# A change to a kernel

A Trainium2 kernel in raw Bass. Each change is traced through the code before it is run; then its result is given, and at the end why.

## The inputs

From the reference program:

~~~python
D_MODEL = 2048
BATCH = 1
SEQ = 256
DEPTH = 1
N_HEADS = 16
QK_NOPE_DIM = 128
ROPE_DIM = 64
V_HEAD_DIM = 128
Q_LORA_RANK = 512
KV_LORA_RANK = 512
MLA_WIDTH = N_HEADS * V_HEAD_DIM
CONV_WIDTH = D_MODEL
CONV_K = 3
ROPE_THETA = 10000.0
RMS_EPS = 1e-6
BLOCK_Q = 128
IN_SPLIT = [
    Q_LORA_RANK,
    KV_LORA_RANK,
    ROPE_DIM,
    MLA_WIDTH,
    CONV_WIDTH,
    CONV_WIDTH,
    CONV_WIDTH,
    CONV_WIDTH,
    D_MODEL,
    D_MODEL,
]
IN_TOTAL = sum(IN_SPLIT)
CHUNK = 64
N_META = 16
Q_BLOCK = 128
N_BRANCH = 2
BRANCH_WIDTH = D_MODEL // 2
HD_A = 128
H_A = BRANCH_WIDTH // HD_A
KV_A = H_A // 2
ROT_A = HD_A // 4
H_IDX = D_MODEL // 128
D_IDX = 64
ROT_IDX = D_IDX // 4
TOPK_MAX = 256
DK_B = 128
H_B = BRANCH_WIDTH // DK_B
DV_B = BRANCH_WIDTH // H_B
ROPE_THETA_2 = 500000.0
EPS = 1e-6
N_IN = sum(SPLIT_SIZES)
_drawn_inputs = setup_inputs
def setup_inputs(seed=0):
    out = dict(first_inputs(seed))
    for name, value in second_inputs(seed + 1).items():
        if name != "x":
            out[name + "_2"] = value
    return out
def setup_inputs(seed=0):
    import zlib
    import numpy as np
    out = dict(_drawn_inputs(seed))
    spreads = {}
    factors = {'q_a_norm_g': 8.0,
     'kv_a_norm_g': 8.0,
     'post_norm_g': 3.682,
     'hgrn_lb_logits_2': 8.0,
     'norm_g_2': 5.945,
     'q_norm_g_2': 8.0,
     'k_norm_g_2': 8.0,
     'idx_k_norm_g_2': 8.0,
     'hgrn_out_norm_g_2': 8.0}
    for name, (base, spread) in spreads.items():
        noise = np.random.default_rng([zlib.crc32(name.encode()), seed]).standard_normal(out[name].shape)
        drawn = base * np.exp(spread * noise) if base else spread * noise
        out[name] = __import__('jax').numpy.asarray(drawn.astype(out[name].dtype))
    for name, factor in factors.items():
        out[name] = (out[name] * factor).astype(out[name].dtype)
    return out
~~~

## The kernel

This version passes the check below. Parts that the changes do not touch are left out, as marked.

~~~python
from collections import deque
from contextlib import ExitStack
import numpy as np
import concourse.bass as bass
from concourse import mybir
F32 = mybir.dt.float32
F32R = mybir.dt.float32r
I32 = mybir.dt.int32
U8 = mybir.dt.uint8
ALU = mybir.AluOpType
ACT = mybir.ActivationFunctionType
AX = mybir.AxisListType.X
P = 128
D = 2048
KT = D // P
S = 256
NMETA = 16
T = S + NMETA
EPS = 1e-6
NEG = -1e30
H1, DN, RD, DV, LORA = 16, 128, 64, 128, 512
# ... lines 22 to 26 left out
HA, KVA, HI, DI, HB = 8, 4, 16, 64, 8
# ... lines 28 to 35 left out
CONSTS = {}
def _constants():
    p = np.arange(P)
    parts, at = [], 0
# ... lines 40 to 70 left out
    def rope(group, half):
# ... lines 72 to 74 left out
        on = (o < 2 * half)[:, None]
# ... lines 76 to 86 left out
LEVELS = (1, 2, 4, 8, 16, 32, 64)
# ... lines 88 to 97 left out
        self.eng, self.own, self.count, self.seen = eng, own, 0, {}
    def wait_ge(self, sem, value):
        if sem is not None and self.seen.get(sem.name, 0) < value:
            self.eng.wait_ge(sem, value)
            self.seen[sem.name] = value
# ... lines 103 to 108 left out
        self.kind, self.args, self.of, self.raised = kind, args, of, {}
# ... lines 110 to 115 left out
        self.sem, self.count, self.steps, self.done, self.split, self.used = sem, {}, [], {}, {}, {}
    def add(self, kind, *args, marks="", dma="", **of):
        s = Step(kind, args, of)
        for names, by in ((marks, 1), (dma, 16)):
            for name in names.split():
                self.count[name] = self.count.get(name, 0) + by
                s.raised.setdefault(name, []).append((self.sem(name), self.count[name]))
        self.steps.append(s)
        return s
# ... lines 125 to 127 left out
        self.ring, self.slot, self.after = ring, slot, after
# ... lines 129 to 136 left out
        after, self.ended[j] = self.ended[j], None
# ... lines 138 to 149 left out
COLS = lambda m: slice(m * P, (m + 1) * P)
# ... lines 151 to 156 left out
    ph = {}
    def put(name, *args, **kw):
        ph[name] = Phase(name, *args, **kw)
# ... lines 160 to 198 left out
def plan_work(sem):
    plan = Plan(sem)
    add, done = plan.add, plan.done
    ph = phases()
    units = plan.units = units_of(ph)
    banks, side, scratch, heads = Ring(5), Ring(3), Ring(5), Ring(3)
    stats, prob, prob_t, prob_m = Ring(6), Ring(2), Ring(2), Ring(2)
# ... lines 206 to 214 left out
    def split():
# ... lines 216 to 242 left out
    def run(p, evac):
        out = {}
        for i in range(p.first, p.end):
            split_to(i + LEAD)
            u = units[i]
            for m, tile in enumerate(u.tiles):
                if u.k0 == 0:
                    out[m] = banks.take()
                last = m == len(u.tiles) - 1
                s = add("tile", i, m, bank=out[m], marks="proj" if u.last else "used" if last else "")
                if last:
                    plan.used[i] = s["proj" if u.last else "used"]
                for d in deferred:
                    d[0] -= 1
                for d in [d for d in deferred if d[0] <= 0]:
                    deferred.remove(d)
                    d[1]()
                if u.last:
                    out[m].ends(evac(u.g, m, out[m].slot, s["proj"]))
            if not (p.hold and i == p.end - 1):
                split_to(i + N_SPLIT)
            if (i - p.first) % p.period == p.period - 1:
                pump()
    def row_factor(what, squares, wait=1, head=None):
# ... lines 267 to 281 left out
        done[what] = s["rf_out"]
    def rope(kind, k, ready, tables, rows=P):
        dup = kind in ("kr", "ki")
# ... lines 285 to 292 left out
        done[kind, k] = st["rope_out"]
    def rope_later(kind, k, ready, tables, rest=0):
# ... lines 295 to 311 left out
    def x_lo(k):
        done["h", k] = add("x_lo", k, marks="op_lo", hi=done["h_hi", k])["op_lo"]
    def x_tile(k):
        b, sc = side.take(), scratch.take() if k else None
        s = add("x_tile", k, marks="xt_t x_T op_hi sq" + (" sq_acc" if k else ""), bank=b, scratch=sc)
# ... lines 317 to 334 left out
    def constants():
# ... lines 336 to 369 left out
    pending.append(constants())
    pending.append(vectors())
    def latent(which):
        def evac(g, m, pb, got):
            sc = scratch.take() if m else None
            s = add("latent", which, m, marks="evac sq" + (" sq_acc" if m else ""), pb=pb, got=got, scratch=sc)
# ... lines 376 to 378 left out
                done["lat_" + which, m] = add("latent_split", which, m, marks="op_hi op_lo", x=s["evac"])["op_lo"]
            later(split_latent)
            if m == 3:
# ... lines 382 to 388 stand in the diff
    def evac_q(g, m, pb, got):
        if m < 2:
            s = add("q_nope", 2 * g + m, marks="evac", pb=pb, got=got)
            done["q", 2 * g + m] = s["evac"]
        else:
            s = add("q_rope", g, marks="evac", pb=pb, got=got)
            pending.append(rope_later("qr", g, s["evac"], "rope1", 1))
# ... lines 396 to 421 left out
    conv_free = {m: [done_key for done_key in ("x_sq", "x_kept", ("h", KT - 1))] for m in range(4)}
# ... lines 423 to 428 left out
    def cgate(j):
        def evac(g, m, pb, got):
            sc = scratch.take()
            s = add("cgate", j, m, marks="evac tap0", pb=pb, got=got, scratch=sc, gate=done["cin", m],
                    free=list(conv_free[m]))
# ... lines 434 to 468 left out
    pending.extend(attention1(h) for h in range(H1))
    for j in range(4):
        for name, evac in (("cin", cin), ("cgate", cgate), ("bgate", bgate), ("zconv", zconv)):
            run(ph[f"{name}{j}"], evac(j))
    if pending or active:
        drain()
    def sigmoid_to(name, free=()):
        def evac(g, m, pb, got):
            k = 4 * g + m
            sc = scratch.take()
            s = add("gate", name, k, marks="evac gate", pb=pb, got=got, scratch=sc, free=list(free))
            sc.ends(s["gate"])
# ... lines 481 to 487 stand in the diff
        return done["yc", k]
    flush()
    run(ph["oconv"], evac_oc)
    done["oc_used"] = plan.used[ph["oconv"].end - 1]
    def silu_times(name, ring, y, free, wait=0):
# ... lines 493 to 530 left out
        sc = scratch.take() if 0 < k < KT - 1 else last_head if k else None
# ... lines 532 to 540 left out
        sc, sc2 = scratch.take(), scratch.take()
# ... lines 542 to 561 left out
        sc, sq = done["x1_sq", k]
# ... lines 563 to 576 left out
        sc = scratch.take()
# ... lines 578 to 588 left out
        sc, sq = done["x1_sq", KT - 1]
# ... lines 590 to 687 left out
    def attention2(h):
# ... lines 689 to 694 left out
        pt, b, b2, pm = prob_t.take(), side.take(), side.take(), prob_m.take()
# ... lines 696 to 709 left out
        sc = scratch.take()
# ... lines 711 to 718 left out
        sc = scratch.take()
# ... lines 720 to 761 left out
        hd.ends(s["o_norm"])
        done["o", h] = s["o_norm"]
# ... lines 764 to 769 stand in the diff
    run(ph["ki"], evac_ki)
    run(ph["ka"], evac_ka)
    run(ph["va"], token_major("va"))
    run(ph["qa2"], evac_qa2)
    width[0] = 2
    run(ph["fb"], evac_fb)
    run(ph["ib"], token_major("ib"))
    run(ph["qb"], evac_qb)
# ... lines 778 to 785 left out
        for half in range(2):
# ... lines 787 to 796 left out
    run(ph["za"], silu_times("ya", gate_ring, "attn2", "mg_used", wait=2))
# ... lines 798 to 830 left out
KEYS = (NMETA + P, T)
PART = ((0, KEYS[0]), (KEYS[0], KEYS[0] + KEYS[1]))
# ... lines 833 to 840 left out
class Memory:
    def __init__(self, nc, ctx, a):
        def sb(name, shape, dt=F32):
# ... lines 844 to 852 left out
        self.rope1 = sb("rope1", [P, 2, S])
        self.fac = sb("factor", [P, 3, T])
        self.small = sb("small", [P, 256])
        self.scratch = [sb(f"scratch{i}", [P, T])[:, :] for i in range(5)]
# ... lines 857 to 859 left out
        self.proj, self.side = psum[:5], psum[5:]
        self.stats = [sb(f"stats{i}", [P, 8])[:, :] for i in range(6)]
        self.kr1 = sb("kr1", [P, S])[:, :]
# ... lines 863 to 868 left out
        self.Q1, self.QR, self.K1 = r(0, 16, H1, S), r(16, 8, H1 // 2, S), r(24, 16, H1, S)
        self.V1, self.G1 = r(40, 16, 2, D), r(56, 16, KT, S)
        self.LAT = self.V1[:, 0, :].rearrange("p (k n) -> p k n", k=8)
        self.OUT1, self.GM, self.XR = r(40, 16, KT, S), self.K1, r(24, 16, KT, S)
# ... lines 873 to 878 stand in the diff
        self.lb, self.oml, self.lbx, self.mx = s2[:, 0:8], s2[:, 8:16], s2[:, 16:32], s2[:, 32:40]
        self.acc_m, self.rkv_col, self.q_gain = s2[:, 40:56], s2[:, 56:58], s2[:, 58:59]
        self.wiT = small3[:, :]
        self.R, self.RR, self.RQ = self.fac[:, 0, 0:S], self.fac[:, 1, 0:S], self.fac[:, 2, 0:S]
        self.F2 = self.fac[:, 1, :]
        self.F2M = self.F2[:, NMETA:T]
        self.QI, self.KI = r(0, 8, 8, S), r(8, 2, T)
        self.KA, self.QA, self.VA = r(9.25, 4.25, KVA, T), r(13.5, 8, HA, S), r(21.5, 6, 3, 512)
        self.FB, self.IB, self.QB = r(27.5, 8.5, HB, T), r(36, 12, 3, 1024), r(48, 8, HB, S)
        self.GA, self.GB = r(56, 16, KT, S), r(29, 16, KT, S)
# ... lines 889 to 895 stand in the diff
        self.x_dram = nc.dram_tensor("x_kept", [P, KT * S], F32, kind="Internal").ap()
        self.x1_dram = nc.dram_tensor("x1_kept", [P, KT * S], F32, kind="Internal").ap()
        self.weights = {n: a[n] for n in ("w_in", "w_q_b", "w_kv_b", "w_o_conv", "w_o_mla", "w_out")}
        self.weights |= {"w_in_2": a["w_in_2"][0], "w_branch_a": a["w_branch_2"][0, 0],
                         "w_branch_b": a["w_branch_2"][0, 1], "w_out_2": a["w_out_2"][0]}
    def region(self, kb0, kb, *shape):
        n = int(np.prod(shape))
        assert n <= 256 * kb
        at = int(kb0 * 256)
        ap = self.arena[:, at:at + n]
        if len(shape) == 1:
            return ap
        if len(shape) == 2:
            return ap.rearrange("p (a b) -> p a b", a=shape[0])
        return ap.rearrange("p (a b c) -> p a b c", a=shape[0], b=shape[1])
    def c(self, name):
        lo, hi = CONSTS[name]
# ... lines 913 to 927 left out
    def out_of(self, u, m, bank):
        kind = u.tiles[m][0]
        return self.proj[bank][:, 0:u.phase.n if kind == "f" else 512 if u.phase.name == "wout2" else S]
    def rope_of(self, kind, k):
        c = self.c
        if kind == "kr":
            return self.kr1, c("rot_k1"), self.rope1[:, 0, :], self.rope1[:, 1, :], c("dup64"), P
        if kind == "qr":
            return self.QR[:, k, :], c("rot_q1"), self.rope1[:, 0, :], self.rope1[:, 1, :], None, P
        if kind == "ki":
            return self.KI, c("rot_i"), c("cos_i"), c("sin_i"), c("dup64"), DI
        if kind == "qi":
            return self.QI[:, k, :], c("rot_i1"), c("cos_i")[:, NMETA:T], c("sin_i")[:, NMETA:T], None, P
# ... lines 941 to 946 stand in the diff
        if what == "rq":
            return self.acc_a, LORA, S, P, None, None
        if what == "rkv":
            return self.acc_b, LORA, S, P, None, self.rkv_col
        if what == "rm":
            return self.acc_m, D, NMETA, P, None, None
# ... lines 953 to 956 left out
        if what == "ki":
            return self.heads[head.slot], DI, T, DI, None, None
        if what == "ka":
            return self.heads[head.slot], P, T, P, None, None
# ... lines 961 to 968 left out
def sync_engine(nc, m, a, plan, S_):
# ... lines 970 to 974 left out
    def load(s):
        i, = s.args
        u = plan.units[i]
        sp.wait_ge(*s.of["free"])
# ... lines 979 to 983 left out
    def load_rows(s):
        dma(m.pos_i, a["positions"]).then_inc(S_("ld_pos"), 16)
        sp.wait_ge(*s.of["zero"])
        for name, src, n in (("post", rows(a["post_norm_g"]), 16), ("norm2", rows(a["norm_g_2"][0]), 16),
# ... lines 988 to 992 left out
            dma(m.rows_in[ROWS[name]:ROWS[name] + n, 0:src.shape[1]], src).then_inc(S_("ld_rows"), 16)
        dma(m.x_meta[0:NMETA, :], a["meta_tokens_2"]).then_inc(S_("ld_meta"), 16)
    def load_x_again(s):
        sp.wait_ge(*plan.done["mg_z"])
        sp.wait_ge(*plan.done["x_kept"])
# ... lines 998 to 1001 left out
    def load_late(s):
        sp.wait_ge(*plan.done["mg", KT - 1])
        dma(m.late, a["const_f"][:, L0:CONSTS["late"][1]]).then_inc(S_("ld_late"), 16)
        dma(m.lvl_in, a["const_lvl"]).then_inc(S_("ld_lvl"), 16)
    def load_x1_back(s):
        sp.wait_ge(*plan.done["x1_kept"])
        sp.wait_ge(*plan.done["mg2_z"])
        dma(m.xT2.rearrange("p k n -> p (k n)"), m.x1_dram).then_inc(S_("ld_x1back"), 16)
    def out2(s):
        g, blk = s.args
        sp.wait_ge(*s["evac"])
        w = slice(g * 512, (g + 1) * 512)
        dma(a["out"][0, blk * P:(blk + 1) * P, w], m.OT[:, blk, w]).then_inc(S_("ld_out"), 16)
    def end(s):
        sp.wait_ge(*s.of["stored"])
    does = dict(load_pre=load_pre, load=load, load_con=load_con, load_rows=load_rows, load_x_again=load_x_again,
                x1_keep=x1_keep, load_late=load_late, load_x1_back=load_x1_back, out2=out2, end=end)
    for s in plan.steps:
        if s.kind in does:
            does[s.kind](s)
def tensor_engine(nc, m, plan, S_):
    pe, done = Stream(nc.tensor, None), plan.done
# ... lines 1024 to 1026 left out
    def mm(dst, lhsT, rhs, start=True, stop=True):
        return nc.tensor.matmul(dst, lhsT, rhs, start=start, stop=stop, skip_group_check=True)
# ... lines 1029 to 1034 left out
    def tile(s):
        i, t = s.args
        u, slot = plan.units[i], i % N_SPLIT
# ... lines 1038 to 1044 left out
        kind, j = u.tiles[t][0], int(u.tiles[t][1])
        for k in range(u.nk):
            kt = u.k0 + k
            operand_ready(u.phase.operand, kt)
            x_hi, x_lo = m.operand(u.phase.operand, kt)
            first, last = kt == 0, kt == u.phase.ktiles - 1
            if kind == "f":
                inst = mm(dst, hi_w[:, k, COLS(j)], x_hi, first, False)
                inst = mm(dst, hi_w[:, k, COLS(j)], x_lo, False, False)
                inst = mm(dst, lo_w[:, k, COLS(j)], x_hi, False, last)
            else:
# ... lines 1056 to 1058 left out
                inst = mm(to, x_hi[:, COLS(j)], w_hi, first, False)
                inst = mm(to, x_lo[:, COLS(j)], w_hi, False, False)
                inst = mm(to, x_hi[:, COLS(j)], w_lo, False, last)
        if u.last:
            inst.then_inc(S_("proj"), 1)
        elif t == len(u.tiles) - 1:
            inst.then_inc(S_("used"), 1)
    def constants(s):
        pe.wait_ge(*done["con"])
    def pre_cols(s):
        bank = s.of["bank"]
# ... lines 1070 to 1073 left out
    def x_tile(s):
        k, = s.args
        bank = s.of["bank"]
# ... lines 1077 to 1081 left out
        turn(b[:, P:S], m.x_in[:, 1, COLS(k)], ident).then_inc(S_("xt_t"), 1)
    def row_sum(s):
# ... lines 1084 to 1088 left out
        for mark in s.of["squares"]:
            pe.wait_ge(*mark)
        for j, lo in enumerate(starts):
            inst = mm(b[0:w, j:j + 1], squares[0:rows, lo:lo + w], ones[0:rows, 0:1], True, more is None)
            if more is not None:
                inst = mm(b[0:w, j:j + 1], more[0:rows, lo:lo + w], ones[0:rows, 0:1], False, True)
        inst.then_inc(S_("rf_sum"), 1)
    def row_spread(s):
# ... lines 1097 to 1102 left out
        at = 0
        for lo in starts:
            new = lo + w - at
            inst = mm(b[:, at:at + new], ones[0:w, :], squares[0:w, at:at + new])
            at += new
        inst.then_inc(S_("rf_row"), 1)
    def cols(s):
        bank = s.of["bank"]
# ... lines 1111 to 1113 left out
    def angle(s):
        bank = s.of["bank"]
        pe.wait_ge(*done["pos_f"])
        pe.wait_ge(*bank.after)
        mm(m.side[bank.slot][:, 0:S], ones[0:1, :], m.pos_f).then_inc(S_("ang_t"), 1)
    def meta_turn(s):
        bank = s.of["bank"]
# ... lines 1121 to 1123 left out
        for k in range(KT):
            inst = turn(b[:, k * NMETA:(k + 1) * NMETA], m.x_meta[0:NMETA, COLS(k)], ident[0:NMETA, 0:NMETA])
        inst.then_inc(S_("meta_t"), 1)
    def rope(s):
        x, rot, cos, sin, dup, rows = m.rope_of(*s.args)
        w = x.shape[1]
# ... lines 1130 to 1134 left out
        mm(m.side[b.slot][:, 0:w], rot[0:rows, :], x[0:rows, :]).then_inc(S_("rope_rot"), 1)
        if dup is not None:
            b = s.of["dup"]
            pe.wait_ge(*b.after)
# ... lines 1139 to 1146 stand in the diff
        pe.wait_ge(*done["qr", h // 2])
        pe.wait_ge(*done["k", h])
        pe.wait_ge(*done["kr", 0])
        mm(b[:, 0:P], m.Q1[:, h, 0:P], m.K1[:, h, 0:P], True, False)
        mm(b[:, 0:P], qr[:, 0:P], kr[:, 0:P], False, True)
        mm(b[:, P:3 * P], m.Q1[:, h, P:S], m.K1[:, h, :], True, False)
        mm(b[:, P:3 * P], qr[:, P:S], kr, False, True).then_inc(S_("at_score"), 1)
# ... lines 1154 to 1160 left out
    def mix1(s):
# ... lines 1162 to 1167 left out
        mm(b[:, P:S], m.V1[:, 1, COLS(h)], pt[:, S:384], False, True).then_inc(S_("at_mix"), 1)
    def ki_turn(s):
# ... lines 1170 to 1173 left out
        turn(b[:, P:S], m.KI[:, NMETA + P:T], ident).then_inc(S_("ki_t"), 1)
    def qa_sum(s):
# ... lines 1176 to 1178 left out
        mm(b[:, 0:1], f[:, 0:P], ones[:, 0:1])
        mm(b[:, 1:2], f[:, P:S], ones[:, 0:1]).then_inc(S_("rf_sum"), 1)
    def tok_turn(s):
        b, x = m.side[s.of["bank"].slot], m.scratch[s.of["scratch"].slot]
        pe.wait_ge(*s.of["bank"].after)
        pe.wait_ge(*s.of["x"])
        turn(b[:, 0:P], x[:, NMETA:NMETA + P], ident)
        turn(b[:, P:S], x[:, NMETA + P:T], ident)
# ... lines 1187 to 1198 stand in the diff
        g, b = h // 2, m.side[s.of["bank"].slot]
        pe.wait_ge(*s.of["bank"].after)
        pe.wait_ge(*done["qa", h])
        pe.wait_ge(*done["ka", g])
        for blk, (lo, hi) in enumerate(PART):
            inst = mm(b[:, lo:hi], m.QA[:, h, COLS(blk)], m.KA[:, g, 0:KEYS[blk]])
        inst.then_inc(S_("at_score"), 1)
    def turn2(s):
        b, b2, p = m.side[s.of["bank"].slot], m.side[s.of["bank2"].slot], m.prob[s.of["prob"].slot]
        pe.wait_ge(*s.of["bank"].after)
        pe.wait_ge(*s.of["bank2"].after)
        pe.wait_ge(*s.of["soft"])
        lo0, lo1 = PART[0][0] + NMETA, PART[1][0] + NMETA
        for j, lo in enumerate((lo0, lo1, lo1 + P)):
            turn(b[:, COLS(j)], p[:, lo:lo + P], ident)
        for blk in range(2):
            inst = turn(b2[0:NMETA, COLS(blk)], p[:, PART[blk][0]:PART[blk][0] + NMETA], ident)
        inst.then_inc(S_("at_turn"), 1)
    def mix2(s):
        h, = s.args
        g, b = h // 2, m.side[s.of["bank"].slot]
        pt, pm = m.prob_t[s.of["prob_t"].slot], m.prob_m[s.of["prob_m"].slot]
        pe.wait_ge(*s.of["bank"].after)
        pe.wait_ge(*s.of["turned"])
# ... lines 1223 to 1229 stand in the diff
        b = m.side[s.of["bank"].slot]
        pe.wait_ge(*s.of["bank"].after)
        pe.wait_ge(S_("rec_k"), pr + 1)
        pe.wait_ge(*done["qb", 2 * pr + 1])
        for j in range(4):
            inst = mm(b[:, COLS(j)], m.kK[:, COLS(j)], q[:, COLS(j)])
        inst.then_inc(S_("rec_t"), 1)
    def rec_level(s):
        pr, li = s.args
        h = LEVELS[li]
        b, half = m.side[s.of["bank"].slot], P // 2
# ... lines 1241 to 1244 left out
        for j in range(4):
            inst = mm(b[:, j * half:(j + 1) * half], m.kL[:, COLS(j)], right(m.qL[:, COLS(j)]))
        inst.then_inc(S_("rec_t"), 1)
# ... lines 1248 to 1253 left out
    def rec_state(s):
# ... lines 1255 to 1257 left out
        pe.wait_ge(*done["kM"])
        pe.wait_ge(*s.of["kd"])
# ... lines 1260 to 1266 stand in the diff
        pr, = s.args
        b = m.side[s.of["bank"].slot]
# ... lines 1269 to 1272 left out
        for j in range(2):
            w = COLS(2 * pr + j)
            for blk in range(2):
                x = slice(j * S + blk * P, j * S + (blk + 1) * P)
                mm(b[:, x], m.IB[:, 1 + blk, w], m.A[:, x], True, False)
                inst = mm(b[:, x], m.St[:, blk * S + j * P:blk * S + (j + 1) * P], m.qL[:, x], False, True)
        inst.then_inc(S_("rec_o"), 1)
    def meta_keys(s):
        half, = s.args
# ... lines 1282 to 1284 left out
        for j in range(4):
            h = 4 * half + j
            inst = turn(b[0:NMETA, COLS(j)], m.kL[:, h * NMETA:(h + 1) * NMETA], ident)
        inst.then_inc(S_("km_t"), 1)
# ... lines 1289 to 1295 left out
    does = dict(tile=tile, constants=constants, pre_cols=pre_cols, x_tile=x_tile, row_sum=row_sum, row_spread=row_spread,
# ... lines 1297 to 1301 left out
        if s.kind in does:
            does[s.kind](s)
def scalar_engine(nc, m, a, plan, S_):
    sc, done, act = Stream(nc.scalar, S_("act_own")), plan.done, nc.scalar.activation
# ... lines 1306 to 1310 left out
    def split(s):
        i, = s.args
        u, r, slot = plan.units[i], i % N_RAW, i % N_SPLIT
        sc.wait_ge(*plan.split[i, "raw"])
        sc.wait_ge(*s.of["free"])
        for src, dst in parts_of(u, m.raw[:, r, 0:u.size], m.whi[:, slot, 0:u.size]):
            act(dst, src, ACT.Copy).then_inc(S_("w_hi"), 1)
    def constants(s):
        sc.wait_ge(*done["con"])
    def x_tile(s):
        k, = s.args
        sc.wait_ge(*s["x_T"])
        sc.wait_ge(*done["pre_cols"])
        act(m.hb_hi[:, k, :], m.xT[:, k, :], ACT.Copy, scale=m.col("pre", k)).then_inc(S_("op_hi"), 1)
# ... lines 1325 to 1332 left out
    def sine(s):
        which, = s.args
        sc.wait_ge(*s["sine_arg"])
        act(m.rope1[:, which, :], m.rope1[:, which, :], ACT.Sin).then_inc(S_("sines"), 1)
# ... lines 1337 to 1339 left out
    def meta_turn(s):
        sc.wait_ge(*s["meta_t"])
        sc.wait_ge(*done["pos_read"])
        act(m.metaT, m.side[s.of["bank"].slot][:, 0:KT * NMETA], ACT.Copy).then_inc(S_("meta_T"), 1)
    def latent(s):
# ... lines 1345 to 1358 left out
    def v(s):
        g, blk = s.args
# ... lines 1361 to 1367 left out
        for i, (lo, hi) in enumerate(parts):
# ... lines 1369 to 1393 left out
    def conv_split(s):
# ... lines 1395 to 1398 left out
        act(m.ob_hi[:, k, 0:S], m.u_t[:, t, :], ACT.Copy).then_inc(S_("op_hi"), 1)
# ... lines 1400 to 1412 left out
    def z_split(s):
# ... lines 1414 to 1416 left out
        sc.wait_ge(*s.of["free"])
        act(m.operand(name, k)[0], y[:, k, :], ACT.Copy).then_inc(S_("op_hi"), 1)
    def merge_split(s):
# ... lines 1420 to 1422 left out
        sc.wait_ge(*s.of["free"])
        act(m.operand(name, k)[0], y[:, k, :], ACT.Copy).then_inc(S_("op_hi"), 1)
    def out1(s):
        k, = s.args
        ps, use = m.proj[s.of["pb"]][:, 0:S], s.of["scratch"]
        sc.wait_ge(*s.of["got"])
        if use is not None:
            sc.wait_ge(*use.after)
        dst = m.acc_a if k == 0 else m.heads[use.slot][:, 0:S] if k == KT - 1 else m.scratch[use.slot][:, 0:S]
        act(dst, ps, ACT.Square).then_inc(S_("sq"), 1)
        sc.wait_ge(*done["attn", H1 - 1])
        act(m.OUT1[:, k, :], ps, ACT.Copy, scale=m.col("post", k)).then_inc(S_("evac_act"), 1)
    def meta_scale(s):
        use = s.of["scratch2"]
        sc.wait_ge(*done["meta_T"])
        sc.wait_ge(*use.after)
        act(m.scratch[use.slot][:, 0:S], m.metaT, ACT.Square).then_inc(S_("meta_sq"), 1)
    def meta_split(s):
# ... lines 1441 to 1443 left out
        act(m.ob_hi[:, :, 0:NMETA], prod, ACT.Copy).then_inc(S_("op_hi"), 1)
    def x1_hi(s):
        k, = s.args
        use = s.of["scratch"]
        sc.wait_ge(*s.of["x1"])
        act(m.ob_hi[:, k, NMETA:T], m.XR[:, k, :], ACT.Copy, scale=m.col("norm2", k)).then_inc(S_("op_hi"), 1)
        sc.wait_ge(*use.after)
        act(m.scratch[use.slot][:, 0:S], m.XR[:, k, :], ACT.Square).then_inc(S_("sq"), 1)
    def ki_turn(s):
        use = s.of["head"]
        sc.wait_ge(*use.after)
        sc.wait_ge(*s.of["x"])
        act(m.heads[use.slot][0:DI, :], m.KI[0:DI, :], ACT.Square).then_inc(S_("head_sq"), 1)
    def ki_norm(s):
        sc.wait_ge(*s["normed"])
        act(m.KI[0:DI, :], m.KI[0:DI, :], ACT.Copy, scale=m.col("ikn")[0:DI, :]).then_inc(S_("ki_gain"), 1)
    def ka_sq(s):
        k, = s.args
        use = s.of["head"]
        sc.wait_ge(*use.after)
        sc.wait_ge(*s.of["x"])
        act(m.heads[use.slot], m.KA[:, k, :], ACT.Square).then_inc(S_("head_sq"), 1)
    def qa_sq(s):
        h, = s.args
        use = s.of["head"]
        sc.wait_ge(*use.after)
        sc.wait_ge(*s.of["x"])
        act(m.heads[use.slot][:, 0:S], m.QA[:, h, :], ACT.Square).then_inc(S_("head_sq"), 1)
        sc.wait_ge(*s["head_sq"])
        sc.wait_ge(*done["q_gain"])
        act(m.QA[:, h, :], m.QA[:, h, :], ACT.Copy, scale=m.q_gain).then_inc(S_("qa_scaled"), 1)
    def tok_turn(s):
        name, k = s.args
# ... lines 1477 to 1482 stand in the diff
        sc.wait_ge(*s["at_score"])
        sc.wait_ge(*use.after)
        act(m.prob[use.slot], m.side[s.of["bank"].slot][:, 0:416], ACT.Relu).then_inc(S_("relu"), 1)
    def scores2(s):
        exponentials(s, PART)
    def turn2(s):
        pt, pm = s.of["prob_t"], s.of["prob_m"]
        sc.wait_ge(*s["at_turn"])
# ... lines 1491 to 1497 stand in the diff
        act(m.QA[:, h, :], m.side[s.of["bank"].slot][:, 0:S], ACT.Copy).then_inc(S_("at_out"), 1)
    def fb(s):
# ... lines 1500 to 1502 left out
    def qb(s):
        k, = s.args
        use = s.of["scratch"]
        sc.wait_ge(*s["evac"])
        sc.wait_ge(*use.after)
        act(m.scratch[use.slot][:, 0:S], m.QB[:, k, :], ACT.Sigmoid).then_inc(S_("sig"), 1)
    def meta_keys(s):
        half, = s.args
        sc.wait_ge(*s["km_t"])
        act(m.kM[0:NMETA, half * 512:(half + 1) * 512], m.side[s.of["bank"].slot][0:NMETA, :], ACT.Copy).then_inc(S_("km"), 1)
    def rec_turn(s):
        sc.wait_ge(*s["kd_t"])
        sc.wait_ge(*s.of["free"])
        act(m.kd, m.side[s.of["bank"].slot][:, 0:S], ACT.Copy).then_inc(S_("kd"), 1)
    def rec_state(s):
        sc.wait_ge(*s["state_t"])
        sc.wait_ge(*s.of["free"])
        act(m.St[:, 0:S], m.side[s.of["bank"].slot][:, 0:S], ACT.Copy).then_inc(S_("state_0"), 1)
    def rec_out(s):
        pr, = s.args
        sc.wait_ge(*s["rec_o"])
        act(m.QB[:, 2 * pr:2 * pr + 2, :].rearrange("p h x -> p (h x)"), m.side[s.of["bank"].slot], ACT.Copy).then_inc(S_("rec_out"), 1)
    def o_sq(s):
        h, = s.args
        use = s.of["head"]
        sc.wait_ge(*use.after)
        sc.wait_ge(*s.of["o"])
        act(m.heads[use.slot][:, 0:S], m.QB[:, h, :], ACT.Square).then_inc(S_("head_sq"), 1)
    def x1_turn(s):
# ... lines 1532 to 1535 left out
        act(m.OT[:, :, COLS(k)], m.side[s.of["bank"].slot][:, 0:S].rearrange("p (b n) -> p b n", b=2),
            ACT.Copy).then_inc(S_("x1_turned"), 1)
    does = dict(first_loads=first_loads, split=split, constants=constants, x_tile=x_tile, x_keep=x_keep, sine=sine,
# ... lines 1539 to 1545 left out
        if s.kind in does:
# ... lines 1547 to 1553 left out
def vector_engine(nc, m, plan, S_):
    ve, done = Stream(nc.vector, S_("dve_own")), plan.done
    v = nc.vector
    tt, ts, stt = v.tensor_tensor, v.tensor_scalar, v.scalar_tensor_tensor
    def split(s):
        i, = s.args
        u, r, slot = plan.units[i], i % N_RAW, i % N_SPLIT
        raw = m.raw[:, r, 0:u.size]
        hi, lo = (parts_of(u, raw, w[:, slot, 0:u.size]) for w in (m.whi, m.wlo))
# ... lines 1563 to 1565 left out
    def constants(s):
        ve.wait_ge(*done["con"])
    def zero_rows(s):
        v.memset(m.rows_in, 0.0).then_inc(S_("rows_zero"), 1)
    def pre_cols(s):
        ve.wait_ge(*s["pre_t"])
        v.tensor_copy(m.cols[:, 0:16], m.side[s.of["bank"].slot][:, 0:16]).then_inc(S_("pre_cols"), 1)
    def x_tile(s):
        k, = s.args
        ve.wait_ge(*s["xt_t"])
        v.tensor_copy(m.xT[:, k, :], m.side[s.of["bank"].slot][:, 0:S]).then_inc(S_("x_T"), 1)
    def x_lo(s):
# ... lines 1578 to 1581 left out
    def row_sum(s):
# ... lines 1583 to 1592 left out
        at = 0
        for j, lo in enumerate(starts):
            new = lo + w - at
            inst = ts(squares[0:w, at:at + new], m.c("ident")[0:w, w - new:w], kept[:, j:j + 1], None, ALU.mult)
# ... lines 1597 to 1602 left out
        v.tensor_copy(dst, m.side[s.of["bank"].slot][:, 0:dst.shape[1]]).then_inc(S_("rf_out"), 1)
    def cols(s):
        ve.wait_ge(*s["cols_t"])
        v.tensor_copy(m.cols[:, 16:P], m.side[s.of["bank"].slot][:, 16:P]).then_inc(S_("cols"), 1)
# ... lines 1607 to 1631 left out
    def sine(s):
# ... lines 1633 to 1654 left out
    def out_by(s, dst, factor, *marks):
        ve.wait_ge(*s.of["got"])
        for mark in marks:
            ve.wait_ge(*mark)
        tt(dst, m.proj[s.of["pb"]][:, 0:dst.shape[1]], factor, ALU.mult).then_inc(S_("evac"), 1)
# ... lines 1660 to 1662 left out
    def latent(s):
# ... lines 1664 to 1671 left out
    def kr(s):
# ... lines 1673 to 1676 left out
    def q_rope(s):
        g, = s.args
        out_by(s, m.QR[:, g, :], m.RQ, done["meta_free"], done["rq"])
# ... lines 1680 to 1682 left out
    def rope(s):
        x, rot, cos, sin, dup, rows = m.rope_of(*s.args)
        w, use = x.shape[1], s.of["scratch"]
        ve.wait_ge(*s["rope_rot"])
        ve.wait_ge(*use.after)
        ve.wait_ge(*done[s.of["tables"]])
        tt(m.scratch[use.slot][:, 0:w], m.side[s.of["bank"].slot][:, 0:w], sin, ALU.mult).then_inc(S_("rope_sin"), 1)
# ... lines 1690 to 1695 stand in the diff
        ve.wait_ge(*s["at_mask"])
        ve.wait_ge(*st.after)
        for i, (lo, hi) in enumerate(parts):
            v.tensor_reduce(f[:, i:i + 1], p[:, lo:hi], AX, ALU.max, negate=True).then_inc(S_("sm_max"), 1)
# ... lines 1700 to 1702 left out
        for i, (lo, hi) in enumerate(parts):
            ts(p[:, lo:hi], p[:, lo:hi], f[:, 4 + i:5 + i], None, ALU.mult).then_inc(S_("sm_out"), 1)
# ... lines 1705 to 1750 left out
    def z_split(s):
        name, k = s.args
        y = {"zm": m.Q1, "ya": m.QA, "yb": m.QB}[name]
        hi, lo = m.operand(name, k)
        ve.wait_ge(*s["op_hi"])
        tt(lo, y[:, k, :], hi.bitcast(F32), ALU.subtract).then_inc(S_("op_lo"), 1)
# ... lines 1757 to 1759 left out
    def merge_split(s):
        name, k = s.args
        y = m.G1 if name == "mg" else m.GA
        hi, lo = m.operand(name, k)
        ve.wait_ge(*s["op_hi"])
        tt(lo, y[:, k, :], hi.bitcast(F32), ALU.subtract).then_inc(S_("op_lo"), 1)
    def meta_scale(s):
        use = s.of["scratch"]
# ... lines 1768 to 1770 left out
        ve.wait_ge(*use.after)
        tt(prod, m.metaf, gains, ALU.mult).then_inc(S_("meta_prod"), 1)
    def meta_split(s):
# ... lines 1774 to 1776 left out
        tt(m.ob_lo[:, :, 0:NMETA], prod, m.ob_hi[:, :, 0:NMETA].bitcast(F32), ALU.subtract).then_inc(S_("op_lo"), 1)
# ... lines 1778 to 1795 left out
    def layer2_free():
        ve.wait_ge(*done["x1_acc"])
        ve.wait_ge(*done["x1_kept"])
        ve.wait_ge(*done["h2", KT - 1])
    def ki(s):
# ... lines 1801 to 1823 left out
        ve.wait_ge(*s.of["sig"])
        ve.wait_ge(*done["lb"])
        ts(m.FB[:, k, :], m.FB[:, k, :], m.oml[:, k:k + 1], m.lb[:, k:k + 1], ALU.mult, ALU.add).then_inc(S_("forget"), 1)
# ... lines 1827 to 1832 stand in the diff
        ve.wait_ge(*s["ki_t"])
        ts(m.wiT.rearrange("p (b h) -> p b h", b=2), b[:, :, DI:DI + HI], W_SCALE, None, ALU.mult).then_inc(S_("wi"), 1)
    def ki_norm(s):
        ve.wait_ge(*s.of["row"])
        ve.wait_ge(*s.of["turned"])
        tt(m.KI[0:DI, :], m.KI[0:DI, :], m.side[s.of["bank"].slot][0:DI, 0:T], ALU.mult).then_inc(S_("normed"), 1)
    def ka_norm(s):
        k, = s.args
        ve.wait_ge(*s.of["row"])
        stt(m.KA[:, k, :], m.KA[:, k, :], m.col("kn"), m.side[s.of["bank"].slot][:, 0:T], ALU.mult, ALU.mult).then_inc(S_("normed"), 1)
# ... lines 1843 to 1845 left out
    def qa_sum(s):
# ... lines 1847 to 1850 left out
    def index_add(s):
# ... lines 1852 to 1856 left out
        for blk, (lo, hi) in enumerate(PART):
            w, score = m.wiT[:, blk * HI + h:blk * HI + h + 1], m.score2[:, lo:hi]
            if h == 0:
                ts(score, p[:, lo:hi], w, None, ALU.mult).then_inc(S_("index"), 1)
            else:
                stt(score, p[:, lo:hi], w, score, ALU.mult, ALU.add).then_inc(S_("index"), 1)
    def select_mask(s):
        ve.wait_ge(*done["score"])
        for blk, (lo, hi) in enumerate(PART):
            ve.step(v.memset(m.score2[0:CHUNK, hi - CHUNK:hi], MASKED))
    def select_best(s):
        for blk, (lo, hi) in enumerate(PART):
# ... lines 1869 to 1876 left out
    def scores2(s):
# ... lines 1878 to 1883 left out
        for blk, (lo, hi) in enumerate(PART):
            inst = stt(m.prob[p.slot][:, lo:hi], b[:, lo:hi], m.q_factor[:, 2 * h + blk:2 * h + blk + 1],
                       m.bias2[:, lo:hi], ALU.mult, ALU.add)
        inst.then_inc(S_("at_mask"), 1)
# ... lines 1888 to 1891 left out
    def doubled(Cp, Rp, h):
        cv, rv = Cp.rearrange("p (b x) -> p b x", x=2 * h), Rp.rearrange("p (b x) -> p b x", x=2 * h)
        nb = cv.shape[1]
        t = ve.step(tt(rv[:, :, 0:h], rv[:, :, 0:h], cv[:, :, 2 * h - 1:2 * h].to_broadcast([P, nb, h]), ALU.mult))
        ve.wait_ge(*t)
# ... lines 1897 to 1902 stand in the diff
        n = HB * NMETA
        fm, cv, rv = m.FB[:, :, 0:NMETA], m.Cb[:, 0:n], m.Rb[:, 0:n]
        ve.wait_ge(*done["fb", HB - 1])
# ... lines 1906 to 1914 left out
    def rec_begin(s):
        pr, = s.args
        F = m.FB[:, 2 * pr:2 * pr + 2, NMETA:T]
        ve.wait_ge(*(done["rec_o", pr - 1] if pr else done["kM"]))
# ... lines 1919 to 1937 left out
    def rec_level(s):
        pr, li = s.args
        h, half = LEVELS[li], P // 2
# ... lines 1941 to 1944 left out
        v.copy_predicated(m.A.rearrange("p (a b x) -> p a b x", a=4, x=2 * h)[:, :, :, h:2 * h],
                          pairs(m.lvl[:, li * half:(li + 1) * half]).unsqueeze(1).to_broadcast([P, 4, half // h, h]),
                          m.side[s.of["bank"].slot][:, 0:4 * half].rearrange("p (a b h) -> p a b h", a=4, h=h)).then_inc(S_("rec_A"), 1)
# ... lines 1948 to 1954 left out
    def rec_state(s):
        b = m.side[s.of["bank"].slot]
        ve.wait_ge(*s["state_0"])
        for j in range(2):
            inst = stt(m.St[:, S + j * P:S + (j + 1) * P], m.St[:, COLS(j)], m.Cb[:, j * S + P - 1:j * S + P],
                       b[:, S + j * P:S + (j + 1) * P], ALU.mult, ALU.add)
        inst.then_inc(S_("state_1"), 1)
# ... lines 1962 to 1965 left out
    def out2(s):
        g, blk = s.args
        w = slice(g * 512, (g + 1) * 512)
# ... lines 1969 to 1975 stand in the diff
                taps=taps, bgate=bgate, zconv=zconv, conv_split=conv_split, gate=gate, oconv=oconv, z_sig=z_sig,
                z_split=z_split, merge=merge, merge_split=merge_split, meta_scale=meta_scale, meta_split=meta_split,
                x1_scale=x1_scale, x1_add=x1_add, x1_finish=x1_finish, ki=ki, qi=qi, ka=ka, qa2=qa2, tok=tok, fb=fb,
                forget=forget, qb=qb, ki_turn=ki_turn, ki_norm=ki_norm, ka_norm=ka_norm, q_gain=q_gain, qa_sum=qa_sum,
# ... lines 1980 to 1983 left out
    for s in plan.steps:
        if s.kind in does:
            does[s.kind](s)
def pool_engine(nc, m, plan, S_):
    po, done = Stream(nc.gpsimd, S_("pool_own")), plan.done
    tt = nc.gpsimd.tensor_tensor
    def constants(s):
        po.wait_ge(*done["con"])
    def add_square(s, acc):
        po.wait_ge(*s["sq"])
        po.wait_ge(*before(s["sq_acc"]))
        tt(acc, acc, m.scratch[s.of["scratch"].slot][:, 0:S], ALU.add).then_inc(S_("sq_acc"), 1)
    def x_tile(s):
        if s.args[0]:
            add_square(s, m.acc_b)
    def latent(s):
        if s.args[1]:
            add_square(s, m.acc_a if s.args[0] == "q" else m.acc_b)
    def out1(s):
        if 0 < s.args[0] < KT - 1:
            add_square(s, m.acc_a)
    def row_sum(s):
# ... lines 2006 to 2009 left out
        po.wait_ge(*s["rf_mean"])
        tt(f if keep is None else keep, f, m.c("neg_half")[0:w, :].to_broadcast([w, len(starts)]), ALU.pow).then_inc(S_("rf_pow"), 1)
    def qa_sum(s):
        h, = s.args
        po.wait_ge(*s["rf_mean"])
        tt(m.q_factor[:, 2 * h:2 * h + 2], m.stats[s.of["st"].slot][:, 0:2], m.c("neg_half").to_broadcast([P, 2]),
           ALU.pow).then_inc(S_("rf_pow"), 1)
    def rope(s):
        x, rot, cos, sin, dup, rows = m.rope_of(*s.args)
        if dup is None:
            po.wait_ge(*s.of["ready"])
            po.wait_ge(*s["rope_rot"])
# ... lines 2022 to 2031 stand in the diff
        tt(m.RR, m.R, m.R, ALU.mult).then_inc(S_("rr"), 1)
    def bgate(s):
        j, t = s.args
        po.wait_ge(*s["evac"])
        tt(m.u_t[:, t, :], m.u_t[:, t, :], m.R, ALU.mult).then_inc(S_("conv_b"), 1)
    def zconv(s):
        j, t = s.args
        z, y = m.scratch[s.of["scratch"].slot][:, 0:S], m.u_t[:, t, :]
        po.wait_ge(*s["sig"])
        tt(z, z, m.heads[s.of["head"].slot][:, 0:S], ALU.mult).then_inc(S_("silu"), 1)
        po.wait_ge(*s["silu"])
        po.wait_ge(*s.of["y"])
        tt(y, z, y, ALU.mult).then_inc(S_("gated"), 1)
    def z_gate(s):
# ... lines 2046 to 2049 left out
        po.wait_ge(*s.of["sig"])
        tt(z, z, ring[s.of["head"].slot][:, 0:S], ALU.mult).then_inc(S_("silu"), 1)
        po.wait_ge(*s["silu"])
        po.wait_ge(*s.of["y"])
        tt(y, z, y, ALU.mult).then_inc(S_("gated"), 1)
    def merge(s):
        name, k = s.args
        y = (m.G1 if name == "mg" else m.GA)[:, k, :]
        po.wait_ge(*s["evac"])
        po.wait_ge(*s.of["other"])
        tt(y, m.scratch[s.of["scratch"].slot][:, 0:S], y, ALU.add).then_inc(S_("merged"), 1)
    def x1_scale(s):
        k, = s.args
        if k >= 2:
            po.wait_ge(*done["rp"])
            po.wait_ge(*done["out", k])
            tt(m.OUT1[:, k, :], m.OUT1[:, k, :], m.RQ, ALU.mult).then_inc(S_("scaled_pool"), 1)
    def x1_finish(s):
        k, = s.args
        sq = m.scratch[s.of["scratch"].slot][:, 0:S]
        if k < KT - 1:
            po.wait_ge(*s.of["sq"])
            po.wait_ge(*before(s["sq_acc"]))
            if k == 0:
                nc.gpsimd.tensor_copy(m.acc_b, sq).then_inc(S_("sq_acc"), 1)
            else:
                tt(m.acc_b, m.acc_b, sq, ALU.add).then_inc(S_("sq_acc"), 1)
    def qb(s):
        k, = s.args
        po.wait_ge(*s["sig"])
        tt(m.QB[:, k, :], m.QB[:, k, :], m.scratch[s.of["scratch"].slot][:, 0:S], ALU.mult).then_inc(S_("qb"), 1)
    def levels(s):
        po.wait_ge(*done["lvl_in"])
        po.wait_ge(*done["meta"])
        nc.gpsimd.tensor_copy(m.lvl, m.lvl_in).then_inc(S_("lvl"), 1)
    def rec_scale(s):
        pr, li = s.args
        h = LEVELS[li]
        left = lambda x: x.rearrange("p (b x) -> p b x", x=2 * h)[:, :, 0:h]
        po.wait_ge(S_("rec_k"), pr + 1)
# ... lines 2090 to 2096 stand in the diff
        if s.kind in does:
            does[s.kind](s)
def build(nc, a, out):
# ... lines 2100 to 2130 left out
~~~

## The check

Each version is built for the chip and then run in the instruction-level simulator with its race detector on. The run must end, and the outputs must be finite and agree with the reference within bounds. A version can fail by a data race, a semaphore race, a deadlock, NaN or inf, wrong values, a read of memory that it has not written, or a refusal by the build. The simulator fills memory that was never written with NaN and refuses most reads of bytes that still belong to an earlier tile.

## Change 1, to the kernel above

~~~diff
--- before.py
+++ after.py
@@ -382,7 +382,10 @@
                 pending.append(factor("r" + which, [s["sq_acc"]], delay=4))
             return s["evac"]
         return evac
+    def clear_halves(kind, free):
+        add("clear_halves", kind, free=free)
     def evac_kr(g, m, pb, got):
+        clear_halves("kr", [done["x_kept"], done["h", KT - 1], done["x_sq"]])
         s = add("kr", marks="evac", pb=pb, got=got)
         pending.append(rope_later("kr", 0, s["evac"], "rope1"))
         return s["evac"]
@@ -481,7 +484,7 @@
             done[name, k] = s["gate"]
             return s["evac"]
         return evac
-    run(ph["gconv"], sigmoid_to("gc", [x for m in range(4) for x in conv_free[m]]))
+    run(ph["gconv"], sigmoid_to("gc", [x for m in range(4) for x in conv_free[m]] + [("attn", H1 - 1)]))
     def evac_oc(g, m, pb, got):
         k = 4 * g + m
         done["yc", k] = add("oconv", k, marks="evac", pb=pb, got=got)["evac"]
@@ -764,6 +767,9 @@
     def level_masks():
         for _ in range(10):
             yield
+        first_over = [done["x1_kept"], done["x1_acc"], done["h2", KT - 1], done["mg", KT - 1]]
+        done["meta_clear"] = add("clear_meta", marks="meta_clear", free=first_over)["meta_clear"]
+        clear_halves("ki", first_over)
         done["lvl"] = add("levels", marks="lvl")["lvl"]
     pending.append(level_masks())
     run(ph["qi"], evac_qi)
@@ -873,6 +879,7 @@
         self.x_in, self.x_meta, self.xT = r(0, 16, 2, D), r(16, 8, D), self.G1
         self.rows_in, self.pos_i = r(24, 1, P), r(25, 1, S)[0:1, :].bitcast(I32)
         self.u_t, self.gate_t = r(56, 4, 4, S), r(60, 4, 4, S)
+        self.KR2, self.KI2 = r(64, 2, 2, S), r(48, 2.25, 2, T)
         self.pos_f, self.metaT = self.small[0:1, 0:S], self.small[:, :]
         self.metaf = self.metaT.rearrange("p (k n) -> p k n", k=KT)
         s2 = self.small2
@@ -889,7 +896,7 @@
         self.late = r(58, 6, CONSTS["late"][1] - L0)
         self.bias2, self.score2 = r(65, 2, 416), r(67, 2, 416)
         self.lvl, self.lvl_in = self.small[:, 0:N_LVL // 4].bitcast(U8), r(69, 2, N_LVL)
-        self.prob_m = [self.rope1[0:NMETA, i, :] for i in range(2)]
+        self.prob_m = [self.rope1[:, i, :] for i in range(2)]
         self.Cb, self.Rb, self.kL, self.qL = r(0, 2, W2), r(2, 2, W2), r(4, 2, W2), r(6, 2, W2)
         self.A, self.kK, self.kd, self.St, self.kM = r(8, 2, W2), r(10, 2, W2), r(12, 1, S), r(21.5, 2, W2), r(23.5, 4, 1024)
         self.xT2, self.OT = r(29, 16, KT, S), r(0, 16, 2, D)
@@ -941,6 +948,8 @@
         if kind == "ka":
             return self.KA[:, k, :], c("rot_a"), c("cos_a"), c("sin_a"), None, P
         return self.QA[:, k, :], c("rot_a"), c("cos_a")[:, NMETA:T], c("sin_a")[:, NMETA:T], None, P
+    def halves_of(self, kind):
+        return self.KR2 if kind == "kr" else self.KI2
     def row_of(self, what, head):
         if what == "r1":
             return self.acc_b, D, S, P, None, None
@@ -1139,8 +1148,7 @@
             mm(m.side[b.slot][:, 0:w], dup[0:rows, :], x[0:rows, :]).then_inc(S_("rope_dup"), 1)
     def scores1(s):
         h, = s.args
-        half = 64 * (h % 2)
-        kr, qr = m.kr1[half:half + 64, :], m.QR[half:half + 64, h // 2, :]
+        kr, qr = m.KR2[:, h % 2, :], m.QR[:, h // 2, :]
         b = m.side[s.of["bank"].slot]
         pe.wait_ge(*s.of["bank"].after)
         pe.wait_ge(*done["q", h])
@@ -1187,12 +1195,12 @@
         turn(b[0:NMETA, S:S + P], x[:, 0:NMETA], ident).then_inc(S_("tok_t"), 1)
     def index(s):
         h, = s.args
-        half, b = 64 * (h % 2), m.side[s.of["bank"].slot]
+        b = m.side[s.of["bank"].slot]
         pe.wait_ge(*s.of["bank"].after)
         pe.wait_ge(*done["qi", h // 2])
         pe.wait_ge(*done["ki", 0])
         for blk, (lo, hi) in enumerate(PART):
-            inst = mm(b[:, lo:hi], m.QI[half:half + 64, h // 2, COLS(blk)], m.KI[half:half + 64, 0:KEYS[blk]])
+            inst = mm(b[:, lo:hi], m.QI[:, h // 2, COLS(blk)], m.KI2[:, h % 2, 0:KEYS[blk]])
         inst.then_inc(S_("at_score"), 1)
     def scores2(s):
         h, = s.args
@@ -1223,7 +1231,7 @@
         pe.wait_ge(*done["va", g])
         mm(b[:, 0:S], m.VA[:, 1, COLS(g)], pt[:, 0:S], True, False)
         mm(b[:, P:S], m.VA[:, 2, COLS(g)], pt[:, S:384], False, False)
-        mm(b[:, 0:S], m.VA[0:NMETA, 0, COLS(g)], pm, False, True).then_inc(S_("at_mix"), 1)
+        mm(b[:, 0:S], m.VA[:, 0, COLS(g)], pm, False, True).then_inc(S_("at_mix"), 1)
     def rec_diag(s):
         pr, = s.args
         q = m.QB[:, 2 * pr:2 * pr + 2, :].rearrange("p h x -> p (h x)")
@@ -1260,7 +1268,7 @@
         pe.wait_ge(*done["ib", 7])
         for j in range(2):
             w = COLS(2 * pr + j)
-            mm(b[:, COLS(j)], m.kM[0:NMETA, w], m.IB[0:NMETA, 0, w])
+            mm(b[:, COLS(j)], m.kM[:, w], m.IB[:, 0, w])
             inst = mm(b[:, S + j * P:S + (j + 1) * P], m.kd[:, COLS(j)], m.IB[:, 1, w])
         inst.then_inc(S_("state_t"), 1)
     def rec_out(s):
@@ -1477,6 +1485,7 @@
         dst, b = m.VA if name == "va" else m.IB, m.side[s.of["bank"].slot]
         sc.wait_ge(*s["tok_t"])
         act(dst[:, 1:3, COLS(k)], b[:, 0:S].rearrange("p (b n) -> p b n", b=2), ACT.Copy)
+        sc.wait_ge(*done["meta_clear"])
         act(dst[0:NMETA, 0, COLS(k)], b[0:NMETA, S:S + P], ACT.Copy).then_inc(S_("tok"), 1)
     def index(s):
         use = s.of["prob"]
@@ -1491,7 +1500,8 @@
         sc.wait_ge(*pt.after)
         act(m.prob_t[pt.slot], m.side[s.of["bank"].slot][:, 0:384], ACT.Copy).then_inc(S_("at_pt"), 1)
         sc.wait_ge(*pm.after)
-        act(m.prob_m[pm.slot], m.side[s.of["bank2"].slot][0:NMETA, 0:S], ACT.Copy).then_inc(S_("at_ptm"), 1)
+        sc.wait_ge(*done["meta_clear"])
+        act(m.prob_m[pm.slot][0:NMETA, :], m.side[s.of["bank2"].slot][0:NMETA, 0:S], ACT.Copy).then_inc(S_("at_ptm"), 1)
     def mix2(s):
         h, = s.args
         sc.wait_ge(*s["at_mix"])
@@ -1690,6 +1700,18 @@
         if dup is not None:
             ve.wait_ge(*s["rope_dup"])
             tt(x, m.side[s.of["dup"].slot][:, 0:w], cos, ALU.mult).then_inc(S_("rope_cos"), 1)
+            two, half, sine = m.halves_of(s.args[0]), P // 2, m.scratch[use.slot][:, 0:w]
+            ve.wait_ge(*s["rope_sin"])
+            ve.wait_ge(*s["rope_cos"])
+            tt(two[0:half, 0, :], x[0:half, :], sine[0:half, :], ALU.add)
+            tt(two[half:P, 1, :], x[half:P, :], sine[half:P, :], ALU.add).then_inc(S_("rope_out"), 1)
+    def clear_halves(s):
+        kind, = s.args
+        two, half = m.halves_of(kind), P // 2
+        for mark in s.of["free"]:
+            ve.wait_ge(*mark)
+        v.memset(two[half:P, 0, :], 0.0)
+        v.memset(two[0:half, 1, :], 0.0)
     def softmax(s, parts):
         p, st = m.prob[s.of["prob"].slot], s.of["st"]
         f = m.stats[st.slot]
@@ -1827,6 +1849,7 @@
     def qb(s):
         k, = s.args
         layer2_free()
+        ve.wait_ge(*done["score"])
         out_by(s, m.QB[:, k, :], m.F2M, done["f2"])
     def ki_turn(s):
         b = m.side[s.of["bank"].slot][:, 0:S].rearrange("p (b n) -> p b n", b=2)
@@ -1897,6 +1920,7 @@
         return tt(cv[:, :, h:2 * h], cv[:, :, h:2 * h], cv[:, :, h - 1:h].to_broadcast([P, nb, h]), ALU.mult)
     def rec_clear(s):
         ve.wait_ge(*done["attn2", HA - 1])
+        v.memset(m.kM, 0.0)
         v.memset(m.qL, 0.0)
         v.memset(m.kL, 0.0).then_inc(S_("rec_clear"), 1)
     def meta_state(s):
@@ -1969,7 +1993,7 @@
         ve.wait_ge(*s.of["got"])
         ve.wait_ge(*s.of["x"])
         tt(m.OT[:, blk, w], m.proj[s.of["pb"]], m.OT[:, blk, w], ALU.add).then_inc(S_("evac"), 1)
-    does = dict(split=split, constants=constants, zero_rows=zero_rows, pre_cols=pre_cols, x_tile=x_tile, x_lo=x_lo,
+    does = dict(clear_halves=clear_halves, split=split, constants=constants, zero_rows=zero_rows, pre_cols=pre_cols, x_tile=x_tile, x_lo=x_lo,
                 row_sum=row_sum, factor_out=factor_out, cols=cols, angle=angle, turns=turns, angle_rest=angle_rest,
                 sine=sine, bounds_exp=bounds_exp, bounds=bounds, latent=latent, latent_split=latent_split, kr=kr,
                 q_nope=q_nope, q_rope=q_rope, k_nope=k_nope, rope=rope, scores1=scores1, cin=cin, cgate=cgate,
@@ -2022,10 +2046,14 @@
             po.wait_ge(*done[s.of["tables"]])
             t = po.step(tt(x, x, cos, ALU.mult))
             po.wait_ge(*t)
-        else:
-            po.wait_ge(*s["rope_cos"])
-        po.wait_ge(*s["rope_sin"])
-        tt(x, x, m.scratch[s.of["scratch"].slot][:, 0:x.shape[1]], ALU.add).then_inc(S_("rope_out"), 1)
+            po.wait_ge(*s["rope_sin"])
+            tt(x, x, m.scratch[s.of["scratch"].slot][:, 0:x.shape[1]], ALU.add).then_inc(S_("rope_out"), 1)
+    def clear_meta(s):
+        for mark in s.of["free"]:
+            po.wait_ge(*mark)
+        nc.gpsimd.memset(m.VA[:, 0, :], 0.0)
+        nc.gpsimd.memset(m.IB[:, 0, :], 0.0)
+        nc.gpsimd.memset(m.rope1[:, :, :], 0.0).then_inc(S_("meta_clear"), 1)
     def rr(s):
         po.wait_ge(*done["r1"])
         po.wait_ge(*done["k", H1 - 1])
@@ -2090,7 +2118,7 @@
         po.wait_ge(*s.of["before"])
         po.wait_ge(*before(s["rec_C"]))
         tt(left(m.kL), left(m.kK), left(m.Rb), ALU.mult).then_inc(S_("rec_left"), 1)
-    does = dict(constants=constants, x_tile=x_tile, latent=latent, out1=out1, row_sum=row_sum, qa_sum=qa_sum, rope=rope,
+    does = dict(clear_meta=clear_meta, constants=constants, x_tile=x_tile, latent=latent, out1=out1, row_sum=row_sum, qa_sum=qa_sum, rope=rope,
                 rr=rr, bgate=bgate, zconv=zconv, z_gate=z_gate, merge=merge, x1_scale=x1_scale, x1_finish=x1_finish,
                 qb=qb, levels=levels, rec_scale=rec_scale)
     for s in plan.steps:
~~~

### Trace

1. The hunks, in order.
- 382: plan step `clear_halves("kr")` ahead of `kr`, with three free marks.
- 484: `gconv` gates gain the free mark `("attn", 15)`.
- 767: plan steps `clear_meta` (new semaphore `meta_clear`) and `clear_halves("ki")`.
- 879: `KR2 = r(64,2,2,S)`, `KI2 = r(48,2.25,2,T)`.
- 896: `prob_m` spans 128 partitions of `rope1`.
- 948: `halves_of`.
- 1148, 1195: `scores1` and `index` contract over 128 rows using `KR2`, `KI2`.
- 1231, 1268: `mix2` and `rec_state` contract over 128 rows of `VA`, `pm`, `kM`, `IB`.
- 1485, 1500: ScalarE waits on `meta_clear`.
- 1700: VectorE `rope` adds into the halves and raises `rope_out`; VectorE `clear_halves`.
- 1849: `qb` waits on `score`.
- 1920: `memset(m.kM)`.
- 1993, 2118: dispatch entries.
- 2046: the GpSimd add is removed for `dup` kinds; GpSimd `clear_meta`.

2. Sizes. `KR2`: 2·256 = 512 ≤ 256·2. `KI2`: 2·272 = 544 ≤ 576. `G1 = r(56,16)` already reaches 72 KiB, so the arena does not grow. Both asserts hold.

3. Aliases. `KR2` at 64–66 KiB is `G1[:, 8:10]`, which is also `xT[:, 8:10]`. The clear waits on `x_kept`, `h` 15 and `x_sq`, the three keys `conv_free` uses for `u_t` and `gate_t`, which also lie over `xT`. The later writer is the `gc` gate, now behind `attn` 15. Attention is drained before `gconv` in plan order, so this wait cannot close a cycle. `KI2` at 48–50.125 KiB lies under `QB[:, 0:3]` and `OUT1[:, 8:11]`. `OUT1` is read by `x1_scale`/`x1_add`, behind `x1_acc`, `x1_kept` and `h2` 15. The writer `qb` now waits on `score`, which follows the last `index` matmul through `relu` and `index_add`. Both aliases are covered.

4. Is the value right? Head h even: `KR2[:,0]` holds the roped key in rows 0:64 and zeros in rows 64:128, so the odd head's half of `QR` is multiplied by 0. Head 1 mirrors this, and head 15 uses `QR[:,7]` with `KR2[:,1]`. The sums equal the old ones. `tt(two[half:P,1], x[half:P], sine[half:P])` has both SBUF inputs starting at partition 64, which is legal. Another reader of `KI`, `ki_turn`, takes columns `DI:DI+HI` of the turned tile before the rope, unchanged.

5. `rope_out` now has two incrementing engines: GpSimd for `qr`, `qi`, `ka`, `qa`, and VectorE for `kr`, `ki`. `Plan.add` numbers a mark by one running count per name: `self.count[name] = self.count.get(name, 0) + by`. Whether `sem(name)` separates engines cannot be seen. The build lines are left out, but `S_("rope_out")` takes the name alone on both engines.

6. Layer 1 by hand. `kr` is the first rope, value 1, from VectorE. `qr` 0 is value 2, from GpSimd. Is the GpSimd increment ordered after the VectorE one? GpSimd for `qr` 0 waits on `ready` (an `evac` raised by VectorE `q_rope`), `rope_rot`, the tables, and `rope_sin`. The `rope_sin` of `qr` 0 is raised by a VectorE instruction issued after the `kr` add. The Trainium skill, "PSUM — Partial Sum Buffer", states that the VectorE queue is strict FIFO and that engine-attached increments fire on completion. It does not state that completions follow issue order. The `evac`→`rope_rot` chain likely makes this direction safe in time, but none of these GpSimd waits names `rope_out` 1.

7. Layer 2 by hand. The printed order is `run(ph["qi"])`, then `run(ph["ki"])`. The earlier count is 1 + 8 = 9, so `qi` 0..7 take 10..17 from GpSimd. `ki` follows from VectorE, at 18 if all `qi` ropes are planned first. `ki` needs its norm and factor before its rope, so this order is the likely one; `rope_later` is left out. VectorE's `ki` add waits on `rope_rot`, `use.after`, the tables, `rope_dup`, `rope_sin` and `rope_cos`. Only `use.after` could be a `rope_out` mark, and only for the previous user of one of five scratch slots. No printed wait ties it to GpSimd's value 17. If `ka` ropes are planned before `ki`, the same gap exists against those. `pe.wait_ge(*done["qi", 7])` at 17 could then be met by `ki`'s increment. TensorE's FIFO does not help, since `index` comes after both ropes. Before the change one engine raised every count. This is a possible semaphore race whose closure depends on unprinted scratch-ring order.

8. `clear_halves`: `v.memset(two[half:P,0,:])` and `v.memset(two[0:half,1,:])` carry no `then_inc`, and the step has no mark. The reader is TensorE `scores1`, which waits on `done["kr",0]`, raised by a later VectorE add to other bytes. The VectorE add waits on `rope_sin` and `rope_cos`, both raised by instructions after the memsets. The order therefore rests on a later increment covering an earlier instruction of the same engine. The unchanged `memset(m.qL)` before the marked `memset(m.kL)` has the same shape, which is only a hint. The Trainium skill does not say that VectorE completes in order. The remaining risk is low but not closed by a line.

9. `clear_meta` on GpSimd. `VA[:,0]` is 21.5–23.5 KiB and `IB[:,0]` is 36–40 KiB, under `QR` and `K1`/`GM`/`XR`; `clear_meta` waits on `first_over`. Each memset writes separate bytes and only the third raises `meta_clear`. The Trainium skill, "GPSIMD Engine Reference", says each core serves its own partitions in FIFO order and an instruction completes when all eight cores finish. The third completion therefore follows each core's earlier work. `rope1` was last read by layer 1 ropes and `mg` 15 lies after all attention. TensorE reads the zeros through `done["va", g]` and `turned`, both raised after ScalarE's `meta_clear` wait. This closes.

10. `memset(m.kM)` covers 23.5–27.5 KiB, over `VA`, after `attn2` 7. ScalarE `meta_keys` writes `kM[0:16]` after `km_t`. That mark follows a turn of `kL`, which is cleared in the same step with `rec_clear` raised after it. The wait on `rec_clear` is in the left-out lines. `St` at 21.5 KiB overwrites `VA[:,0]` only after attention. `IB[:,0]` rows 16:128 stay zero, since `GB` is written in a later phase.

11. Deadlock? `done["meta_clear"]` must exist at build: `scalar_engine` runs after the whole plan is made, so it does. At run time GpSimd and VectorE wait on layer 1 marks planned earlier. `qb` waits on `score`, which needs `index_add` earlier on VectorE's own queue. With `index` pumped from `pending` during `ka`, `va`, `qa2`, `fb` and `ib`, whether all 16 heads are planned before `run(ph["qb"])` is in left-out lines. A hang is possible there.

12. Weighing. Values, shapes and space hold. The fault resting on printed lines is step 7: one counted semaphore raised from two engines, with no wait ordering VectorE's `ki` increment against GpSimd's. Below it rank the unmarked memsets of step 8 and the possible hang of step 11. The forecast is a semaphore race on `rope_out`, with a pass possible if the scratch ring happens to order the increments.

Verdict before the run: it fails with a semaphore race (chance of passing: 36 in 100).

### Result

The version passed the check. It also gave the right result on a Trainium2 chip.

## Why change 1 passed

A near version failed with a data race:

~~~text
RaceCondition: Serialization hazard (Pool instruction with Q7 core 4 writing SBUF partitions 64-79 then Pool instruction with Q7 core 0 writing SBUF partitions 64-79): the earlier instruction is Pool instruction #28 and engine Pool is only synchronized with Pool instructions through #27 when the current instruction issues; two Q7 cores both reading, or both writing, the same 16 SBUF partitions at the same time can corrupt data and hang the Pool engine (seen on trn2 hardware). Make the Pool engine wait for the earlier instruction's completion before it issues the current one.
Earlier instruction:
[cut]
~~~

From that version to this one (the hunks that bear on the fault; 3 others are left out):

~~~diff
--- before.py
+++ after.py
@@ -1701,4 +1701,16 @@
             ve.wait_ge(*s["rope_dup"])
             tt(x, m.side[s.of["dup"].slot][:, 0:w], cos, ALU.mult).then_inc(S_("rope_cos"), 1)
+            two, half, sine = m.halves_of(s.args[0]), P // 2, m.scratch[use.slot][:, 0:w]
+            ve.wait_ge(*s["rope_sin"])
+            ve.wait_ge(*s["rope_cos"])
+            tt(two[0:half, 0, :], x[0:half, :], sine[0:half, :], ALU.add)
+            tt(two[half:P, 1, :], x[half:P, :], sine[half:P, :], ALU.add).then_inc(S_("rope_out"), 1)
+    def clear_halves(s):
+        kind, = s.args
+        two, half = m.halves_of(kind), P // 2
+        for mark in s.of["free"]:
+            ve.wait_ge(*mark)
+        v.memset(two[half:P, 0, :], 0.0)
+        v.memset(two[0:half, 1, :], 0.0)
     def softmax(s, parts):
         p, st = m.prob[s.of["prob"].slot], s.of["st"]
@@ -2035,22 +2047,6 @@
             t = po.step(tt(x, x, cos, ALU.mult))
             po.wait_ge(*t)
-        else:
-            po.wait_ge(*s["rope_cos"])
-        po.wait_ge(*s["rope_sin"])
-        sine = m.scratch[s.of["scratch"].slot][:, 0:x.shape[1]]
-        if dup is None:
-            tt(x, x, sine, ALU.add).then_inc(S_("rope_out"), 1)
-        else:
-            two, half = m.halves_of(s.args[0]), P // 2
-            po.wait_ge(*done["halves", s.args[0]])
-            tt(two[0:half, 0, :], x[0:half, :], sine[0:half, :], ALU.add)
-            tt(two[half:P, 1, :], x[half:P, :], sine[half:P, :], ALU.add).then_inc(S_("rope_out"), 1)
-    def clear_halves(s):
-        kind, = s.args
-        two, half = m.halves_of(kind), P // 2
-        for mark in s.of["free"]:
-            po.wait_ge(*mark)
-        nc.gpsimd.memset(two[half:P, 0, :], 0.0)
-        nc.gpsimd.memset(two[0:half, 1, :], 0.0).then_inc(S_("halves"), 1)
+            po.wait_ge(*s["rope_sin"])
+            tt(x, x, m.scratch[s.of["scratch"].slot][:, 0:x.shape[1]], ALU.add).then_inc(S_("rope_out"), 1)
     def clear_meta(s):
         for mark in s.of["free"]:
~~~

The weakest place was the writes to half the partitions of `two`, which is `KR2` or `KI2`. In the near version GpSimd ran `nc.gpsimd.memset(two[half:P, 0, :], 0.0)` and `tt(two[half:P, 1, :], ...)`, both starting at partition 64.

The deciding rule comes from the message: two Q7 cores must not write the same 16 partitions unless Pool waits for the earlier instruction to complete. The message has core 4 and then core 0 writing partitions 64-79. That fits a full-width instruction (#28) followed by one that starts at partition 64. The pair is cut. The later instruction is likely that first memset, whose `free` waits did not cover #28.

On trn2 this has been seen to corrupt data and hang the engine, as the message says; the near version was not run on a chip.

This version issues those writes as `v.memset` and VectorE `tt`, which involve no Q7 core. Both SBUF inputs of `tt(two[half:P, 1, :], x[half:P, :], sine[half:P, :], ALU.add)` start at partition 64, in the same quadrant. `rope_out` is raised by the last of these VectorE writes, and the race detector accepted it as covering the unmarked memsets. The correct chip result is a separate observation and does not prove every schedule.

The trace in hindsight. Steps 7 and 12 went wrong. Step 7 says "No printed wait ties it to GpSimd's value 17", but it listed only the direct waits of VectorE and followed none back.

A chain through GpSimd is partly printed. `row_of` has a `"ki"` entry, GpSimd `row_sum` raises `rf_pow`, and `ki_norm` waits on `s.of["row"]`. The `ki` rope therefore likely follows a GpSimd instruction queued behind the `qi` ropes. This link is inferred, not run, and the plan order is left out. Step 12 nonetheless called this a "fault resting on printed lines", after step 7 had said its closure depends on unprinted order.

The counts 9, 10..17 and 18 and the KiB ranges recount correctly. Step 9 reached the right result, but by the message's rule it holds because each `clear_meta` memset starts at partition 0. Its premise that each core keeps its own fixed partitions is false: the cores are counted from the operand's start partition, so core k handles partitions start+16k to start+16k+15. The unmarked memsets (step 8) and the hang (step 11) did not show as faults.

To carry over. When a counted semaphore gains a second incrementing engine, follow the waits back through the other engines before calling the increments unordered.
